# A change to a kernel

A Trainium2 kernel in Tile for eight cores. Each change is traced through the code before it is run; then its result is given, and at the end why.

## The inputs

From the reference program:

~~~python
D_MODEL = 1024
BATCH = 1
SEQ = 2048
DEPTH = 1
W_A = D_MODEL // 2
CONV_A_WIDTH = 31
DIFF_HEAD_DIM = 64
N_DIFF_HEADS = 4
W_B = N_DIFF_HEADS * 2 * DIFF_HEAD_DIM
W_C = D_MODEL // 2
CONV_C_WIDTH = 3
N_BRANCH = 3
Q_BLOCK = 128
NORM_EPS = 1e-6
SUBLN_EPS = 1e-5
SPLIT_SIZES = (W_A, W_A, W_A,
               W_B, W_B, W_B, W_B,
               W_C, W_C, W_C, W_C,
               N_BRANCH * D_MODEL)
N_IN = sum(SPLIT_SIZES)
SPLIT_IDX = tuple(int(i) for i in np.cumsum(SPLIT_SIZES)[:-1])
kernel_name = "hybrid_conformer_diffattn_shortconv_gated"
_drawn_inputs = setup_float32
def setup_float32(seed: int = 0) -> dict:
    key = jax.random.key(0)
    ks = jax.random.split(key, 20)
    f32 = jnp.float32
    nrm = lambda k, shape, scale: jax.random.normal(k, shape, f32) * scale
    return {
        "x": jax.random.normal(ks[0], (BATCH, SEQ, D_MODEL), f32),
        "norm_g": 1.0 + nrm(ks[1], (DEPTH, D_MODEL), 0.05),
        "w_in": nrm(ks[2], (DEPTH, D_MODEL, N_IN), D_MODEL ** -0.5),
        "gate_b": nrm(ks[3], (DEPTH, N_BRANCH * D_MODEL), 0.02),
        "conv_a_w": nrm(ks[4], (DEPTH, CONV_A_WIDTH, W_A), CONV_A_WIDTH ** -0.5),
        "conv_a_b": nrm(ks[5], (DEPTH, W_A), 0.02),
        "ln_a_g": 1.0 + nrm(ks[6], (DEPTH, W_A), 0.05),
        "ln_a_b": nrm(ks[7], (DEPTH, W_A), 0.02),
        "w_a_out": nrm(ks[8], (DEPTH, W_A, D_MODEL), W_A ** -0.5),
        "lam_q1": nrm(ks[9], (DEPTH, DIFF_HEAD_DIM), 0.1),
        "lam_k1": nrm(ks[10], (DEPTH, DIFF_HEAD_DIM), 0.1),
        "lam_q2": nrm(ks[11], (DEPTH, DIFF_HEAD_DIM), 0.1),
        "lam_k2": nrm(ks[12], (DEPTH, DIFF_HEAD_DIM), 0.1),
        "subln_g": 1.0 + nrm(ks[13], (DEPTH, 2 * DIFF_HEAD_DIM), 0.05),
        "w_b_out": nrm(ks[14], (DEPTH, W_B, D_MODEL), W_B ** -0.5),
        "conv_c_w": nrm(ks[15], (DEPTH, CONV_C_WIDTH, W_C), CONV_C_WIDTH ** -0.5),
        "w_c_out": nrm(ks[16], (DEPTH, W_C, D_MODEL), W_C ** -0.5),
        "w_o": nrm(ks[17], (DEPTH, D_MODEL, D_MODEL), D_MODEL ** -0.5),
        "final_g": 1.0 + nrm(ks[18], (D_MODEL,), 0.05),
    }
def setup_float32(seed=0):
    import zlib
    import numpy as np
    out = dict(_drawn_inputs(seed))
    spreads = {}
    factors = {'gate_b': 8.0,
     'conv_a_b': 8.0,
     'ln_a_g': 5.205,
     'ln_a_b': 24.757,
     'lam_q1': 30.025,
     'lam_k1': 44.299,
     'lam_k2': 34.584,
     'subln_g': 4.714,
     'lam_q2': 8.0}
    for name, (base, spread) in spreads.items():
        noise = np.random.default_rng([zlib.crc32(name.encode()), seed]).standard_normal(out[name].shape)
        drawn = base * np.exp(spread * noise) if base else spread * noise
        out[name] = __import__('jax').numpy.asarray(drawn.astype(out[name].dtype))
    for name, factor in factors.items():
        out[name] = (out[name] * factor).astype(out[name].dtype)
    return out
def setup_inputs():
    return {k: jnp.asarray(v).astype(jnp.bfloat16) for k, v in setup_float32(0).items()}
~~~

## The kernel

This version passes the check below.

~~~python
from concourse import mybir
import concourse.bass as bass
from concourse.masks import make_identity
BF = mybir.dt.bfloat16
F32 = mybir.dt.float32
AX = mybir.AxisListType
AF = mybir.ActivationFunctionType
ALU = mybir.AluOpType
NEG = -1.0e30
G = [list(range(8))]
SHARD = ("core_a", "core_b", "hbm")
PE_ = mybir.EngineType.PE
ACT_ = mybir.EngineType.Activation
DVE_ = mybir.EngineType.DVE
DEPTH = 3
FILL = 41
def input_shard_spec():
    return {
        "x": (None, SHARD, None),
        "conv_a_w": (None, None, SHARD),
    }
def kernel(tc, ins, outs):
    nc = tc.nc
    with (
        tc.sbuf_pool(name="const", bufs=1) as cp,
        tc.sbuf_pool(name="wseg", bufs=7) as wp,
        tc.sbuf_pool(name="tmp", bufs=2) as tp,
        tc.sbuf_pool(name="tmpa", bufs=4) as ta,
        tc.sbuf_pool(name="pexp", bufs=4) as xp,
        tc.psum_pool(name="pmm", bufs=2) as pmm,
        tc.psum_pool(name="ps1", bufs=1) as ps1,
        tc.psum_pool(name="ps2", bufs=2) as ps2,
        tc.psum_pool(name="po", bufs=2) as pop,
        tc.sbuf_pool(name="shared", bufs=1) as sp,
        tc.sbuf_pool(name="evp", bufs=2) as ep,
    ):
        steps = body(tc, nc, ins, outs[0], cp, wp, tp, ta, xp, pmm, ps1, ps2, pop, sp, ep)
        with tc.manual_schedule(engines={PE_, DVE_, ACT_}):
            next(steps)
        with tc.manual_schedule(engines={PE_}):
            env = next(steps)
        with tc.manual_schedule(engines={PE_, DVE_, ACT_}):
            finish_t1(tc, env)
def body(tc, nc, ins, out, cp, wp, tp, ta, xp, pmm, ps1, ps2, pop, sp, ep):
    V, S, P, T = nc.vector, nc.scalar, nc.gpsimd, nc.tensor
    xt = cp.tile([128, 2, 1024], BF, name="xt")
    nc.sync.dma_start(out=xt[:, 0, :], in_=ins["x"][0, 0:128, :])
    ng = cp.tile([128, 8], BF, name="ng")
    nc.scalar.dma_start(out=ng[:], in_=ins["norm_g"].rearrange("o (p k) -> p (o k)", k=8))
    nc.sync.dma_start(out=xt[:, 1, :], in_=ins["x"][0, 128:256, :])
    loads = []
    def after(i, j):
        tc.add_manual_dep(i.ins, j.ins.name, mybir.DependencyInfo(mybir.DependencyClass.Sync, mybir.DependencyReason.DATA), reason="order")
    def load(o, i):
        ld = nc.sync.dma_start(out=o, in_=i).ins
        if len(loads) >= DEPTH:
            tc.add_manual_dep(ld, loads[-DEPTH].name, mybir.DependencyInfo(mybir.DependencyClass.Sync, mybir.DependencyReason.DATA), reason="bounded prefetch")
        loads.append(ld)
    def load_seg(s):
        w = wp.tile([128, 8, 512], BF, name="wseg")
        src = ins["w_in"][0, :, s * 512:(s + 1) * 512].rearrange("(p k) c -> p k c", k=8)
        for h in range(2):
            load(w[:, 4 * h:4 * h + 4], src[:, 4 * h:4 * h + 4])
        return w
    def load_out(n):
        w = wp.tile([128, 4, 1024], BF, name="wseg")
        pat = "(b p) d -> p b d" if n == "w_b_out" else "(p b) d -> p b d"
        src = ins[n][0].rearrange(pat, b=4)
        for h in range(2):
            load(w[:, 2 * h:2 * h + 2], src[:, 2 * h:2 * h + 2])
        return w
    segs = {}
    for s in (3, 4, 5, 1, 0):
        segs[s] = load_seg(s)
    mhalf = cp.tile([128, 1], F32, name="mhalf")
    P.memset(mhalf[:], -0.5)
    warm = cp.tile([128, 1], F32, name="warm")
    S.activation(warm[:], mhalf[:], AF.Exp)
    ident = cp.tile([128, 128], BF, name="ident")
    P.memset(ident[:], 0.0)
    identd = P.affine_select(out=ident[:], in_=ident[:], compare_op=ALU.not_equal, fill=1.0, base=0, pattern=[[-1, 128]], channel_multiplier=1)
    QT = cp.tile([65, 2048], BF, name="QT")
    KT = cp.tile([65, 2048], BF, name="KT")
    QT2 = cp.tile([128, 2048], BF, name="QT2")
    KT2 = cp.tile([128, 2048], BF, name="KT2")
    VV = cp.tile([128, 16, 129], BF, name="VV")
    wt = cp.tile([128, 512], BF, name="wt")
    V.memset(wt[:], 0.0)
    V.memset(VV[:, :, 128:129], 1.0)
    after(P.memset(KT[64:65, :], 1.0), identd)
    rx = cp.tile([128, 4, 260], BF, name="rx")
    V.memset(rx[:, :, 0:4], 0.0)
    hr = cp.tile([128, 9, 8], BF, name="hr")
    V.memset(hr[:, 0:1, :], 0.0)
    mcols = []
    for j in range(4):
        mc = cp.tile([128, 65], BF, name=f"mcol{j}")
        V.memset(mc[:], 0.0)
        mcols.append(mc)
    def rsq(o, i, pr=slice(0, 128)):
        n = i.shape[1]
        P.tensor_tensor(out=o[pr], in0=i[pr], in1=mhalf[pr].to_broadcast([pr.stop - pr.start, n]), op=ALU.pow)
    def keep_warm(n):
        wm = ps1.tile([128, 2, 512], F32, name="s1")
        for _ in range(n):
            T.matmul(wm[:, 0, :], ident[:], wt[:], start=True, stop=True)
    keep_warm(4)
    hT = cp.tile([128, 8, 256], BF, name="hT")
    hraw = sp.tile([128, 8, 256], BF, name="hraw", tag="shA")
    junk = sp.tile([128, 2, 1024], BF, name="junk", tag="shB")
    ss = cp.tile([128, 2], F32, name="ss")
    ng32 = cp.tile([128, 8], F32, name="ng32")
    V.tensor_copy(ng32[:], ng[:])
    id32 = cp.tile([128, 128], F32, name="id32")
    V.tensor_copy(id32[:], ident[:])
    S.activation(junk[:, 0, :], xt[:, 0, :], AF.Square, accum_out=ss[:, 0:1])
    pts = []
    for t in range(2):
        pt = pmm.tile([128, 8, 128], BF, name="mm")
        for k in range(8):
            T.transpose(pt[:, k, :], xt[:, t, k:1024:8], ident[:])
        pts.append(pt)
    keep_warm(3)
    for t, k in ((0, 0), (0, 4), (1, 0), (1, 4)):
        if (t, k) == (1, 0):
            for kk in range(4):
                S.activation(hraw[:, kk, 128:256], pts[1][:, kk, :], AF.Copy, scale=ng32[:, kk:kk + 1])
        else:
            V.tensor_tensor(out=hraw[:, k:k + 4, t * 128:(t + 1) * 128], in0=pts[t][:, k:k + 4, :], in1=ng[:, k:k + 4].unsqueeze(2).to_broadcast([128, 4, 128]), op=ALU.mult)
    S.activation(junk[:, 1, :], xt[:, 1, :], AF.Square, accum_out=ss[:, 1:2])
    rs = cp.tile([128, 2], F32, name="rs")
    V.tensor_scalar(out=rs[:], in0=ss[:], scalar1=1.0 / 1024, scalar2=1e-6, op0=ALU.mult, op1=ALU.add)
    rsq(rs, rs)
    rsb = []
    for t in range(2):
        rb = tp.tile([128, 128], F32, name="rb")
        P.tensor_copy(rb[:], rs[:, t:t + 1].to_broadcast([128, 128]))
        rsb.append(rb)
    pair = cp.tile([128, 2, 64], F32, name="pair")
    for n in range(2):
        P.tensor_tensor(out=pair[:, n, :], in0=id32[:, 0:64], in1=id32[:, 64:128], op=ALU.add)
    def proj(ps, w, cols, rhs=None):
        for k in range(8):
            T.matmul(ps, w[:, k, cols], hT[:, k, :] if rhs is None else hT[:, k, rhs], start=(k == 0), stop=(k == 7))
    def blk(b):
        return slice(b, 512, 4)
    qs = sp.tile([128, 4, 256], BF, name="qs", tag="shC")
    ks = sp.tile([128, 4, 256], BF, name="ks", tag="shD")
    vs = sp.tile([128, 2, 8, 128], BF, name="vs", tag="shB")
    rsp = ps1.tile([128, 2, 512], F32, name="s1")
    rsf = cp.tile([128, 256], F32, name="rsf")
    for s, dst in ((3, qs), (4, ks)):
        if s == 3:
            pss = [pmm.tile([128, 2, 256], F32, name="mm") for _ in range(2)]
        else:
            pss = [ps2.tile([128, 2, 256], F32, name="s2", tag="s2") for _ in range(2)]
        for kh in (0, 4):
            if s == 3 and kh == 4:
                for t in range(2):
                    T.matmul(rsp[:, 0, t * 128:(t + 1) * 128], rsb[t][:], id32[:], start=True, stop=True)
                S.copy(rsf[:], rsp[:, 0, 0:256])
            for b in range(4):
                for k in range(kh, kh + 4):
                    T.matmul(pss[b // 2][:, b % 2, :], segs[s][:, k, blk(b)], hraw[:, k, :], start=(k == 0 and b % 2 == 0), stop=(k == 7), skip_group_check=True)
        for b2 in range(2):
            V.tensor_tensor(out=dst[:, b2 * 2:b2 * 2 + 2, :], in0=pss[b2][:], in1=rsf[:].unsqueeze(1).to_broadcast([128, 2, 256]), op=ALU.mult)
        hh = slice(0, 4) if s == 3 else slice(4, 8)
        V.tensor_tensor(out=hT[:, hh, :], in0=hraw[:, hh, :], in1=rsf[:].unsqueeze(1).to_broadcast([128, 4, 256]), op=ALU.mult)
    for t in range(2):
        ps = pmm.tile([128, 512], F32, name="mm")
        for k in range(8):
            T.matmul(ps[:], hraw[:, k, t * 128:(t + 1) * 128], segs[5][:, k, :], start=(k == 0), stop=(k == 7))
        S.activation(vs[:, t, 0:8:2, :], ps[:].rearrange("p (h e) -> p h e", h=4), AF.Copy, scale=rs[:, t:t + 1])
        last_v = V.tensor_copy(vs[:, t, 1:8:2, :], vs[:, t, 0:8:2, :])
    with tc.collective(replica_groups=G, shared_outs=[QT[0:64, :], KT[0:64, :], QT2[64:128, :], KT2[64:128, :], VV[:, :, 0:128]], sems=5) as cc:
        i0 = cc.remote_dma_broadcast_einops(QT[0:64, :].rearrange("p (r t) -> p r t", r=8), qs[:], remote_sem=cc.sems[0], rearrange="R (S c) b t -> S (b c) R t", sizes={"c": 16})
        i3 = cc.remote_dma_broadcast_einops(QT2[64:128, :].rearrange("p (r t) -> p r t", r=8), qs[:], remote_sem=cc.sems[3], rearrange="R (S c) b t -> S (b c) R t", sizes={"c": 16})
        i1 = cc.remote_dma_broadcast_einops(KT[0:64, :].rearrange("p (r t) -> p r t", r=8), ks[:], remote_sem=cc.sems[1], rearrange="R (S c) b t -> S (b c) R t", sizes={"c": 16})
        i4 = cc.remote_dma_broadcast_einops(KT2[64:128, :].rearrange("p (r t) -> p r t", r=8), ks[:], remote_sem=cc.sems[4], rearrange="R (S c) b t -> S (b c) R t", sizes={"c": 16})
        i2 = cc.remote_dma_broadcast_einops(VV[:, :, 0:128], vs[:].rearrange("p t s e -> p t (s e)"), remote_sem=cc.sems[2], rearrange="R p t (S e) -> S p (R t) e")
        cc.wait_inc(cc.sems[0], i0, acquire=[QT[0:64, :]])
        cc.wait_inc(cc.sems[1], i1, acquire=[KT[0:64, :]])
        cc.wait_inc(cc.sems[3], i3, acquire=[QT2[64:128, :]])
        cc.wait_inc(cc.sems[4], i4, acquire=[KT2[64:128, :]])
        cc.wait_inc(cc.sems[2], i2, acquire=[VV[:, :, 0:128]])
    par = cp.tile([128, 48], F32, name="par")
    hgb = cp.tile([128, 24], F32, name="hgb")
    maskq = cp.tile([128, 128], BF, name="maskq")
    P.memset(maskq[:], 0.0)
    P.affine_select(out=maskq[:], in_=maskq[:], compare_op=ALU.is_ge, fill=NEG, base=0, pattern=[[-1, 128]], channel_multiplier=1)
    maskk = cp.tile([128, 128], BF, name="maskk")
    P.memset(maskk[:], 0.0)
    P.affine_select(out=maskk[:], in_=maskk[:], compare_op=ALU.is_ge, fill=NEG, base=0, pattern=[[1, 128]], channel_multiplier=-1)
    onesm = cp.tile([128, 128], BF, name="onesm")
    V.memset(onesm[:], 1.0 / 512.0)
    negid = cp.tile([128, 128], BF, name="negid")
    V.tensor_scalar(out=negid[:], in0=ident[:], scalar1=-1.0, scalar2=None, op0=ALU.mult)
    yield
    for s in (8, 9):
        segs[s] = load_seg(s)
    par16 = cp.tile([128, 48], BF, name="par16")
    lamv = cp.tile([128, 4, 64], BF, name="lamv")
    sg = cp.tile([128, 128], BF, name="sg")
    fg = cp.tile([128, 1024], BF, name="fg")
    nc.sync.dma_start(out=par16[:, 24:28], in_=ins["conv_a_b"].rearrange("o (p b) -> p (o b)", b=4))
    nc.sync.dma_start(out=par16[:, 28:32], in_=ins["ln_a_g"].rearrange("o (p b) -> p (o b)", b=4))
    nc.sync.dma_start(out=par16[:, 32:36], in_=ins["ln_a_b"].rearrange("o (p b) -> p (o b)", b=4))
    nc.sync.dma_start(out=par16[:, 36:48].rearrange("p (k b) -> p k b", b=4), in_=ins["conv_c_w"][0].rearrange("k (p b) -> p k b", b=4))
    nc.sync.dma_start(out=par16[:, 0:24].rearrange("p (i b) -> p i b", b=4), in_=ins["gate_b"][0].rearrange("(i p b) -> p i b", b=4, p=128))
    for j, n in enumerate(("lam_q1", "lam_k1", "lam_q2", "lam_k2")):
        nc.sync.dma_start(out=lamv[:, j, :], in_=ins[n][0, :].partition_broadcast(128))
    nc.sync.dma_start(out=sg[:], in_=ins["subln_g"][0, :].partition_broadcast(128))
    Wq = cp.tile([128, 40, 4], BF, name="Wq")
    P.memset(Wq[:], 0.0)
    for j in range(8):
        q0 = max(0, 9 - j)
        k0 = q0 + j - 9
        n = min(40 - q0, 31 - k0)
        nc.sync.dma_start(out=Wq[j * 16:(j + 1) * 16, q0:q0 + n, :], in_=ins["conv_a_w"][0, k0:k0 + n, :].rearrange("k (c b) -> c k b", b=4))
    pidv = nc.vector.partition_id()
    CB, LG, LB, CW = 24, 28, 32, 36
    u = sp.tile([128, 4, 8, 32], BF, name="u", tag="shE")
    for b in range(4):
        ps = pmm.tile([128, 2, 256], F32, name="mm")
        proj(ps[:, 0, :], segs[1], blk(b))
        proj(ps[:, 1, :], segs[0], blk(b))
        tg = ta.tile([128, 256], F32, name="tga", tag="tA")
        S.activation(tg[:], ps[:, 0, :], AF.Tanh, scale=0.5)
        last_u = V.scalar_tensor_tensor(out=u[:, b].rearrange("p j g -> p g j"), in0=tg[:].rearrange("p (g j) -> p g j", j=8), scalar=1.0, in1=ps[:, 1, :].rearrange("p (g j) -> p g j", j=8), op0=ALU.add, op1=ALU.mult)
    with tc.collective(replica_groups=G, shared_outs=[rx[:, b, 4:260] for b in range(4)], sems=4) as cc:
        for b in range(4):
            i0 = cc.remote_dma_broadcast_einops(rx[:, b, 4:260].rearrange("p (r g) -> p r g", r=8), u[:, b], remote_sem=cc.sems[b], rearrange="R (S c) j g -> S (j c) R g", sizes={"c": 16})
        for b in range(4):
            cc.wait_inc(cc.sems[b], i0, acquire=[rx[:, b, 4:260]])
    after(V.tensor_copy(par[:], par16[:]), last_u)
    V.tensor_scalar(out=hgb[:], in0=par[:, 0:24], scalar1=0.5, scalar2=None, op0=ALU.mult)
    E16 = cp.tile([128, 16], BF, name="E16")
    with nc.allow_low_precision("sum of a 0/1 row with a single 1"):
        V.tensor_reduce(out=E16[:], in_=ident[:].rearrange("p (j c) -> p c j", c=16), axis=AX.X, op=ALU.add)
    V.tensor_scalar(out=E16[:], in0=E16[:], scalar1=0.5, scalar2=None, op0=ALU.mult)
    Tm = cp.tile([128, 4, 5, 8, 16], BF, name="Tm")
    for b in range(4):
        for jp in range(8):
            P.tensor_tensor(out=Tm[:, b, :, jp, :], in0=E16[:].unsqueeze(1).to_broadcast([128, 5, 16]), in1=Wq[:, 7 - jp:40:8, b].unsqueeze(2).to_broadcast([128, 5, 16]), op=ALU.mult)
    pc = cp.tile([128, 4, 258], BF, name="pc")
    actc = cp.tile([128, 4, 256], BF, name="actc")
    hs = cp.tile([128, 4, 2], BF, name="hs")
    for s in (2, 11, 12, 7, 10):
        segs[s] = load_seg(s)
    fg2 = cp.tile([128, 512], BF, name="fg2")
    x2 = cp.tile([128, 2, 512], BF, name="x2")
    def load_late():
        nc.sync.dma_start(out=fg[:], in_=ins["final_g"][:].partition_broadcast(128))
        for n in range(2):
            nc.sync.dma_start(out=fg2[n * 64:(n + 1) * 64, :], in_=ins["final_g"][n * 512:(n + 1) * 512].partition_broadcast(64))
            nc.sync.dma_start(out=x2[n * 64:(n + 1) * 64], in_=ins["x"][0, 128:256, n * 512:(n + 1) * 512].rearrange("(g p) c -> p g c", g=2))
    scz = cp.tile([128, 4, 256], BF, name="scz")
    saz = cp.tile([128, 4, 8, 32], BF, name="saz")
    tgt = cp.tile([128, 24, 256], BF, name="tgt")
    ysend = cp.tile([128, 4, 8, 32], BF, name="ysend")
    yr = cp.tile([128, 4, 8, 32], BF, name="yr")
    yb = sp.tile([128, 4, 256], BF, name="yb", tag="shC")
    ycen = cp.tile([128, 4, 256], BF, name="ycen")
    ysq = sp.tile([128, 4, 256], BF, name="ysq", tag="shD")
    vln = cp.tile([128, 2], F32, name="vln")
    za = sp.tile([128, 4, 256], BF, name="za", tag="shE")
    tza = sp.tile([128, 4, 256], F32, name="tza", tag="shB")
    acta = cp.tile([128, 4, 256], BF, name="acta")
    mac = cp.tile([128, 8, 256], BF, name="mac")
    sg4 = cp.tile([128, 128], F32, name="sg4")
    gz = cp.tile([128, 2, 512], BF, name="gz")
    actbT = cp.tile([128, 4, 256], BF, name="actbT")
    mT = sp.tile([128, 8, 256], BF, name="mT", tag="shA")
    osend = cp.tile([128, 8, 128], BF, name="osend0")
    osend2 = [cp.tile([64, 8, 128], BF, name=f"osend2{t}") for t in range(2)]
    orec = [cp.tile([128, 8, 128], BF, name=f"orec{t}") for t in range(2)]
    nlam = cp.tile([128, 1], F32, name="nlam")
    tail = []
    def mm():
        if tail:
            tail.append(1)
            if len(tail) % 2:
                return ps2.tile([128, 512], F32, name="s2", tag="s2")
        return pmm.tile([128, 512], F32, name="mm", tag="mm")
    def gates(w, s):
        for b2 in range(2):
            ps = pmm.tile([128, 2, 256], F32, name="mm")
            for b in range(2):
                proj(ps[:, b, :], w, blk(b2 * 2 + b))
                if b == 0:
                    yield
            for b in range(2):
                d = s * 4 + b2 * 2 + b
                S.activation(tgt[:, d, :], ps[:, b, :], AF.Tanh, bias=hgb[:, d:d + 1], scale=0.5)
            yield
    def gates_t(w, s, t):
        tok = slice(t * 128, (t + 1) * 128)
        ps = mm()
        for b in range(4):
            proj(ps[:, b * 128:(b + 1) * 128], w, blk(b), tok)
            if b == 1:
                yield
        for b in range(4):
            d = s * 4 + b
            S.activation(tgt[:, d, tok], ps[:, b * 128:(b + 1) * 128], AF.Tanh, bias=hgb[:, d:d + 1], scale=0.5)
        yield
    def out_proj(n, act, g0):
        w = load_out(n)
        for d2 in range(4):
            ps = pmm.tile([128, 2, 256], F32, name="mm")
            for d in range(2):
                dd = d2 * 2 + d
                hf, b = dd // 4, dd % 4
                for k in range(4):
                    T.matmul(ps[:, d, :], w[:, k, hf * 512 + b:hf * 512 + 512:4], act[:, k, :], start=(k == 0), stop=(k == 3))
            gd = slice(g0 + d2 * 2, g0 + d2 * 2 + 2)
            md = mac[:, d2 * 2:d2 * 2 + 2, :]
            V.scalar_tensor_tensor(out=md, in0=tgt[:, gd, :], scalar=1.0, in1=ps[:], op0=ALU.add, op1=ALU.mult)
            yield
    def b_z(t):
        ps = mm()
        for k in range(8):
            T.matmul(ps[:], hT[:, k, t * 128:(t + 1) * 128], segs[6][:, k, :], start=(k == 0), stop=(k == 7))
            if k == 3:
                yield
        tb = ta.tile([128, 512], F32, name="tb", tag="tA")
        S.activation(tb[:], ps[:], AF.Tanh, scale=0.5)
        V.scalar_tensor_tensor(out=tb[:], in0=tb[:], scalar=1.0, in1=ps[:], op0=ALU.add, op1=ALU.mult)
        P.tensor_tensor(out=gz[:, t, :].rearrange("p (h e) -> p h e", h=4), in0=tb[:].rearrange("p (h e) -> p h e", h=4), in1=sg4[:].unsqueeze(1).to_broadcast([128, 4, 128]), op=ALU.mult)
        yield
    def a_out(t):
        w = segs["wa"]
        av_ = acta[:].rearrange("p b (j g) -> p b j g", g=32)[:, :, :, t * 16:(t + 1) * 16]
        for hf in range(2):
            ps = mm()
            for b in range(4):
                for k in range(4):
                    T.matmul(ps[:, b * 128:(b + 1) * 128].rearrange("p (j g) -> p j g", g=16), w[:, k, hf * 512 + b:hf * 512 + 512:4], av_[:, k], start=(k == 0), stop=(k == 3))
            mt = ta.tile([128, 4, 128], BF, name="mt", tag="tA")
            for b in range(4):
                V.scalar_tensor_tensor(out=mt[:, b].rearrange("p (g j) -> p j g", j=8), in0=tgt[:, hf * 4 + b, t * 128:(t + 1) * 128].rearrange("p (g j) -> p j g", j=8), scalar=1.0, in1=ps[:, b * 128:(b + 1) * 128].rearrange("p (j g) -> p j g", g=16), op0=ALU.add, op1=ALU.mult)
            md = mac[:, hf * 4:hf * 4 + 4, t * 128:(t + 1) * 128]
            V.tensor_tensor(out=md, in0=md, in1=mt[:], op=ALU.add)
            yield
    def b_out(wb, t0, n):
        tok = slice(t0, t0 + n)
        for hf in range(2):
            ps = mm()
            for b in range(4):
                for k in range(4):
                    T.matmul(ps[:, b * n:(b + 1) * n], wb[:, k, hf * 512 + b:hf * 512 + 512:4], actbT[:, k, tok], start=(k == 0), stop=(k == 3))
            mt = ta.tile([128, 4, n], BF, name="mt", tag="tA")
            V.scalar_tensor_tensor(out=mt[:], in0=tgt[:, 8 + hf * 4:12 + hf * 4, tok], scalar=1.0, in1=ps[:, 0:4 * n].rearrange("p (b t) -> p b t", b=4), op0=ALU.add, op1=ALU.mult)
            V.tensor_tensor(out=mT[:, hf * 4:hf * 4 + 4, tok], in0=mac[:, hf * 4:hf * 4 + 4, tok], in1=mt[:], op=ALU.add)
            yield
    def b_chain(t, pr=slice(0, 128)):
        ov = orec[t][pr].rearrange("p (h m) e -> p h m e", m=2)
        av = ta.tile([128, 4, 128], F32, name="av", tag="tA")
        V.scalar_tensor_tensor(out=av[pr], in0=ov[:, :, 1, :], scalar=nlam[pr], in1=ov[:, :, 0, :], op0=ALU.mult, op1=ALU.add)
        sq = ta.tile([128, 4, 128], F32, name="sq", tag="tA")
        V.tensor_scalar(out=sq[pr], in0=av[pr], scalar1=2.0 ** 65, scalar2=-(2.0 ** 65), op0=ALU.min, op1=ALU.max)
        S.activation(sq[pr], sq[pr], AF.Square, scale=2.0 ** -40)
        yield
        sr = tp.tile([128, 4], F32, name="sr")
        V.tensor_reduce(out=sr[pr], in_=sq[pr], axis=AX.X, op=ALU.add)
        sv = tp.tile([128, 4], F32, name="sv")
        V.tensor_scalar(out=sv[pr], in0=sr[pr], scalar1=1.0 / 128, scalar2=1e-5 * 2.0 ** -80, op0=ALU.mult, op1=ALU.add)
        rsq(sv, sv, pr)
        fin_ok = tp.tile([128, 4], F32, name="finok")
        V.tensor_scalar(out=fin_ok[pr], in0=sr[pr], scalar1=2.0 ** 48, scalar2=2.0 ** -40, op0=ALU.is_lt, op1=ALU.mult)
        yield
        V.tensor_tensor(out=sv[pr], in0=sv[pr], in1=fin_ok[pr], op=ALU.mult)
        ab = tp.tile([128, 4, 128], BF, name="ab")
        for h in range(4):
            V.scalar_tensor_tensor(out=ab[pr, h, :], in0=av[pr, h, :], scalar=sv[pr, h:h + 1], in1=gz[pr, t, h * 128:(h + 1) * 128], op0=ALU.mult, op1=ALU.mult)
        return ab
    def b_transpose(ab, t0, pr=slice(0, 128)):
        n = pr.stop - pr.start
        pt = pmm.tile([128, 1024], BF, name="mm", tag="mm")
        for h in range(4):
            T.transpose(pt[:, h * n:(h + 1) * n], ab[pr, h, :], ident[pr, pr])
        S.copy(actbT[:, :, t0:t0 + n], pt[:, 0:4 * n].rearrange("p (h t) -> p h t", h=4))
    def w_o(wo, t):
        tok = slice(t * 128, (t + 1) * 128)
        y = cp.tile([128, 1024], F32, name="y")
        fs = tp.tile([128, 2], F32, name="fs")
        fin = cp.tile([128, 1024], BF, name=f"fin{t}")
        pss = [mm(), mm()]
        for kh in (0, 4):
            for n in range(2):
                for k in range(kh, kh + 4):
                    T.matmul(pss[n][:], mT[:, k, tok], wo[n][:, k // 4, k % 4, :], start=(k == 0), stop=(k == 7))
                if kh == 4:
                    yn = y[:, n * 512:(n + 1) * 512]
                    V.scalar_tensor_tensor(out=yn, in0=pss[n][:], scalar=0.5, in1=xt[:, t, n * 512:(n + 1) * 512], op0=ALU.mult, op1=ALU.add)
                    S.activation(fin[:, n * 512:(n + 1) * 512], yn, AF.Square, accum_out=fs[:, n:n + 1])
                    if n == 0:
                        P.tensor_tensor(out=yn, in0=yn, in1=fg[:, 0:512], op=ALU.mult)
                yield
        fr = tp.tile([128, 1], F32, name="fr")
        V.tensor_tensor(out=fr[:], in0=fs[:, 0:1], in1=fs[:, 1:2], op=ALU.add)
        V.tensor_scalar(out=fr[:], in0=fr[:], scalar1=1.0 / 1024, scalar2=1e-6, op0=ALU.mult, op1=ALU.add)
        rsq(fr, fr)
        V.tensor_scalar(out=fin[:, 0:512], in0=y[:, 0:512], scalar1=fr[:], scalar2=None, op0=ALU.mult)
        V.scalar_tensor_tensor(out=fin[:, 512:1024], in0=y[:, 512:1024], scalar=fr[:], in1=fg[:, 512:1024], op0=ALU.mult, op1=ALU.mult)
        evs = [ep.tile([128, 8, 512], BF, name="ev") for n in range(2)]
        with tc.collective(replica_groups=G, shared_outs=[e[:] for e in evs], sems=2) as cc:
            for n in range(2):
                i0 = cc.remote_dma_broadcast_einops(evs[n][:], fin[:, n * 512:(n + 1) * 512], remote_sem=cc.sems[n], repeat="R p f -> S p R f")
            for n in range(2):
                cc.wait_inc(cc.sems[n], i0, acquire=[evs[n][:]])
        for n in range(2):
            nc.sync.dma_start(out=out[0].rearrange("(r t p) d -> p r t d", t=2, p=128)[:, :, t, n * 512:(n + 1) * 512], in_=evs[n][:])
    evB = []
    def w_o64(wo, g):
        tok = slice(128 + 64 * g, 192 + 64 * g)
        ps = mm()
        for k in range(8):
            for n in range(2):
                T.matmul(ps[n * 64:(n + 1) * 64, :], mT[:, k, tok], wo[n][:, k // 4, k % 4, :], start=(k == 0), stop=(k == 7), skip_group_check=True)
        yield
        y = ta.tile([128, 512], F32, name="y2", tag="tA")
        fs = tp.tile([128, 1], F32, name="fs2")
        fin = cp.tile([128, 512], BF, name=f"fin2{g}")
        V.scalar_tensor_tensor(out=y[:], in0=ps[:], scalar=0.5, in1=x2[:, g, :], op0=ALU.mult, op1=ALU.add)
        S.activation(fin[:], y[:], AF.Square, accum_out=fs[:])
        yield
        pq = mm()
        T.matmul(pq[:, 0:1], pair[:].rearrange("p n t -> p (n t)"), fs[:], start=True, stop=True)
        fr = tp.tile([128, 1], F32, name="fr")
        V.tensor_scalar(out=fr[:], in0=pq[:, 0:1], scalar1=1.0 / 1024, scalar2=1e-6, op0=ALU.mult, op1=ALU.add)
        rsq(fr, fr)
        yield
        fi = V.scalar_tensor_tensor(out=fin[:], in0=y[:], scalar=fr[:], in1=fg2[:], op0=ALU.mult, op1=ALU.mult)
        ev = ep.tile([128, 8, 512], BF, name="ev")
        with tc.collective(replica_groups=G, shared_outs=[ev[:]], sems=1) as cc:
            i0 = cc.remote_dma_broadcast_einops(ev[:], fin[:], remote_sem=cc.sems[0], repeat="R p f -> S p R f")
            cc.wait_inc(cc.sems[0], i0, acquire=[ev[:]])
        if g == 0:
            evB.append(ev)
            return
        for e, gg, n in ((evB[0], 0, 0), (evB[0], 0, 1), (ev, 1, 0), (ev, 1, 1)):
            st = nc.sync.dma_start(out=out[0].rearrange("(r t p) d -> p r t d", t=4, p=64)[:, :, 2 + gg, n * 512:(n + 1) * 512], in_=e[n * 64:(n + 1) * 64])
            if gg == 0:
                after(st, fi)
    def filler():
        for b in range(4):
            ps = pmm.tile([128, 2, 256], F32, name="mm")
            proj(ps[:, 0, :], segs[8], blk(b))
            yield
            proj(ps[:, 1, :], segs[9], blk(b))
            ccs = ta.tile([128, 256], F32, name="ccs", tag="tA")
            S.copy(ccs[:], ps[:, 0, :])
            V.tensor_tensor(out=pc[:, b, 2:258], in0=ccs[:], in1=ps[:, 1, :], op=ALU.mult)
            yield
        P.tensor_copy(hs[:], pc[:, :, 256:258])
        with tc.collective(replica_groups=G, shared_outs=[hr[:, 1:9, :]], sems=1) as cc:
            i0 = cc.remote_dma_broadcast_einops(hr[:, 1:9, :], hs[:].rearrange("p b t -> p (b t)"), remote_sem=cc.sems[0], repeat="R p f -> S p R f")
            cc.wait_inc(cc.sems[0], i0, acquire=[hr[:, 1:9, :]])
        for b2 in range(2):
            ps = pmm.tile([128, 2, 256], F32, name="mm")
            for b in range(2):
                proj(ps[:, b, :], segs[2], blk(b2 * 2 + b))
                if b == 0:
                    yield
            tz2 = ta.tile([128, 2, 256], F32, name="tz2", tag="tA")
            S.activation(tz2[:], ps[:], AF.Tanh, scale=0.5)
            for b in range(2):
                V.scalar_tensor_tensor(out=saz[:, b2 * 2 + b].rearrange("p j g -> p g j"), in0=tz2[:, b].rearrange("p (g j) -> p g j", j=8), scalar=1.0, in1=ps[:, b].rearrange("p (g j) -> p g j", j=8), op0=ALU.add, op1=ALU.mult)
            yield
        w0, w1 = segs[11], segs[12]
        yield from gates(w0, 0)
        for b2 in range(2):
            ps = pmm.tile([128, 2, 256], F32, name="mm")
            for b in range(2):
                bb = b2 * 2 + b
                for m in range(5):
                    T.matmul(ps[:, b, :], Tm[:, bb, m].rearrange("p j c -> p (j c)"), rx[:, bb, m:m + 256], start=(m == 0), stop=(m == 4))
            S.copy(ysend[:, b2 * 2:b2 * 2 + 2].rearrange("p b r g -> p b (r g)"), ps[:])
            yield
        with tc.collective(replica_groups=G, shared_outs=[yr[:, b] for b in range(4)], sems=4) as cc:
            for b in range(4):
                i0 = cc.remote_dma_broadcast_einops(yr[:, b], ysend[:, b], remote_sem=cc.sems[b], rearrange="R (j c) S g -> S (R c) j g", sizes={"c": 16})
            for b in range(4):
                cc.wait_inc(cc.sems[b], i0, acquire=[yr[:, b]])
        w4 = load_seg(15)
        yield from gates(w1, 1)
        w5 = load_seg(16)
        V.tensor_copy(pc[:, :, 0:2], hr[:, bass.ds(pidv, 1), :].rearrange("p o (b t) -> p (o b) t", t=2))
        for b in range(4):
            cv = ta.tile([128, 256], F32, name="cv", tag="tA")
            S.activation(cv[:], pc[:, b, 0:256], AF.Copy, scale=par[:, CW + b:CW + 1 + b])
            for k in (1, 2):
                V.scalar_tensor_tensor(out=cv[:], in0=pc[:, b, k:k + 256], scalar=par[:, CW + 4 * k + b:CW + 1 + 4 * k + b], in1=cv[:], op0=ALU.mult, op1=ALU.add)
            ps = pmm.tile([128, 2, 256], F32, name="mm")
            proj(ps[:, 0, :], segs[7], blk(b))
            yield
            proj(ps[:, 1, :], segs[10], blk(b))
            tz = ta.tile([128, 256], F32, name="tz", tag="tA")
            S.activation(tz[:], ps[:, 1, :], AF.Tanh, scale=0.5)
            V.scalar_tensor_tensor(out=scz[:, b, :], in0=tz[:], scalar=1.0, in1=ps[:, 1, :], op0=ALU.add, op1=ALU.mult)
            V.tensor_tensor(out=cv[:], in0=cv[:], in1=ps[:, 0, :], op=ALU.mult)
            V.scalar_tensor_tensor(out=actc[:, b, :], in0=cv[:], scalar=0.5, in1=scz[:, b, :], op0=ALU.mult, op1=ALU.mult)
            yield
        yrf = yr[:].rearrange("p b j g -> p b (j g)")
        for b in range(4):
            S.activation(yb[:, b, :], yrf[:, b, :], AF.Identity, bias=par[:, CB + b:CB + 1 + b])
        it = gates(w4, 4)
        yield next(it)
        pst = pmm.tile([128, 512], F32, name="mm")
        for b in range(4):
            T.matmul(pst[:, 0:256], onesm[:], yb[:, b, :], start=(b == 0), stop=(b == 3))
        V.tensor_tensor(out=ycen[:], in0=yb[:], in1=pst[:, 0:256].unsqueeze(1).to_broadcast([128, 4, 256]), op=ALU.subtract)
        S.activation(ysq[:], ycen[:], AF.Square)
        yield from it
        pvr = pmm.tile([128, 512], F32, name="mm")
        for t in range(2):
            for b in range(4):
                T.matmul(pvr[:, t:t + 1], ysq[:, b, t * 128:(t + 1) * 128], onesm[:, 0:1], start=(b == 0), stop=(b == 3))
        V.tensor_scalar(out=vln[:], in0=pvr[:, 0:2], scalar1=1e-6, scalar2=None, op0=ALU.add)
        rsq(vln, vln)
        rbs = []
        for t in range(2):
            rb = tp.tile([128, 128], F32, name="rb")
            P.tensor_copy(rb[:], vln[:, t:t + 1].to_broadcast([128, 128]))
            rbs.append(rb)
        it = gates(w5, 5)
        yield next(it)
        yield next(it)
        prl = pmm.tile([128, 512], F32, name="mm")
        for t in range(2):
            T.matmul(prl[:, t * 128:(t + 1) * 128], rbs[t][:], id32[:], start=True, stop=True)
        V.tensor_tensor(out=ycen[:], in0=ycen[:], in1=prl[:, 0:256].unsqueeze(1).to_broadcast([128, 4, 256]), op=ALU.mult)
        for b in range(4):
            S.activation(za[:, b, :], ycen[:, b, :], AF.Identity, bias=par[:, LB + b:LB + 1 + b], scale=par[:, LG + b:LG + 1 + b])
        S.activation(tza[:], za[:], AF.Tanh, scale=0.5)
        V.scalar_tensor_tensor(out=tza[:], in0=tza[:], scalar=1.0, in1=za[:], op0=ALU.add, op1=ALU.mult)
        last_a = V.scalar_tensor_tensor(out=acta[:], in0=tza[:], scalar=0.25, in1=saz[:].rearrange("p b j g -> p b (j g)"), op0=ALU.mult, op1=ALU.mult)
        yield from it
        yield from out_proj("w_c_out", actc, 16)
        lp = cp.tile([128, 2, 64], F32, name="lp")
        lpi = V.tensor_tensor(out=lp[:], in0=lamv[:, 0:4:2, :], in1=lamv[:, 1:4:2, :], op=ALU.mult)
        ls = cp.tile([128, 2], F32, name="ls")
        after(lpi, last_a)
        V.tensor_reduce(out=ls[:], in_=lp[:], axis=AX.X, op=ALU.add)
        le = cp.tile([128, 2], F32, name="le")
        S.activation(le[:], ls[:], AF.Exp)
        V.tensor_tensor(out=nlam[:], in0=le[:, 1:2], in1=le[:, 0:1], op=ALU.subtract)
        V.tensor_scalar(out=nlam[:], in0=nlam[:], scalar1=-0.2, scalar2=None, op0=ALU.add)
        after(V.tensor_scalar(out=sg4[:], in0=sg[:], scalar1=0.4, scalar2=None, op0=ALU.mult), last_a)
        segs[6] = load_seg(6)
        yield from b_z(0)
        wa = load_out("w_a_out")
        segs["wa"] = wa
        yield from a_out(0)
        load_late()
        segs[13], segs[14] = load_seg(13), load_seg(14)
        segs["wb"] = load_out("w_b_out")
        for n in range(2):
            w = wp.tile([128, 2, 4, 512], BF, name="wseg")
            for hf in range(2):
                load(w[:, hf], ins["w_o"][0, hf * 512:(hf + 1) * 512, n * 512:(n + 1) * 512].rearrange("(p b) c -> p b c", b=4))
            wo.append(w)
        ch0 = b_chain(0)
        next(ch0)
        next(ch0)
        ab0 = last(ch0)
        yield from gates_t(segs[13], 2, 0)
        yield from gates_t(segs[14], 3, 0)
        b_transpose(ab0, 0)
        yield
        yield from b_out(segs["wb"], 0, 128)
        yield from w_o(wo, 0)
        yield from b_z(1)
        yield from a_out(1)
        ab1 = last(b_chain(1, slice(0, 64)))
        b_transpose(ab1, 128, slice(0, 64))
        yield
    def last(g):
        try:
            while True:
                next(g)
        except StopIteration as e:
            return e.value
    wo = []
    fl = filler()
    steps = [0, 0]
    def fill_even():
        steps[0] += 1
        while steps[1] * 50 < steps[0] * FILL:
            next(fl, None)
            steps[1] += 1
    def fill(n=1):
        for _ in range(n):
            next(fl, None)
    chunks = [[0, 2, 4, 6], [8, 10, 12, 14], [1, 3, 5, 7], [9, 11, 13, 15]]
    def pass1(c):
        for j, i in enumerate(chunks[c]):
            ng_ = (i + 8) // 8
            mx = tp.tile([128, 2], F32, name="mx")
            for g in range(ng_):
                t = min(8, i + 1 - 8 * g)
                kb0 = 8 * g
                s1 = ps1.tile([128, 2, 512], F32, name="s1")
                qa = QT[0:64, i * 128:(i + 1) * 128]
                qb = QT2[64:128, i * 128:(i + 1) * 128]
                last = (g == ng_ - 1)
                h = (t + 1) // 2
                dst = mx[:, g:g + 1] if ng_ == 2 else mcols[j][:, 64:65]
                if t == 1:
                    T.matmul(s1[:, 0, 0:128], qa, KT[0:64, kb0 * 128:(kb0 + 1) * 128], start=True, stop=False)
                    T.matmul(s1[:, 0, 0:128], ident[:], maskq[:], start=False, stop=True)
                    V.tensor_reduce(out=dst, in_=s1[:, 0, 0:128], axis=AX.X, op=ALU.max)
                else:
                    k1 = kb0 + t - h
                    T.matmul(s1[:, 0, 0:h * 128], qa, KT[0:64, kb0 * 128:(kb0 + h) * 128], start=True, stop=True)
                    T.matmul(s1[:, 1, 0:h * 128], qb, KT2[64:128, k1 * 128:(k1 + h) * 128], start=True, stop=not last)
                    if last:
                        T.matmul(s1[:, 1, (h - 1) * 128:h * 128], ident[:], maskq[:], start=False, stop=True)
                    V.tensor_reduce(out=dst, in_=s1[:, :, 0:h * 128], axis=AX.XY, op=ALU.max)
                yield
            if ng_ == 2:
                V.tensor_reduce(out=mcols[j][:, 64:65], in_=mx[:], axis=AX.X, op=ALU.max)
        yield
        pm = pmm.tile([128, 512], F32, name="mm")
        for j in range(4):
            T.matmul(pm[0:65, j * 128:(j + 1) * 128], mcols[j][:], negid[:], start=True, stop=True)
        i = chunks[c][0]
        S.copy(QT[64:65, :].rearrange("p (i t) -> p i t", t=128)[:, i:i + 7:2, :], pm[64:65, :].rearrange("p (i t) -> p i t", t=128))
        yield
    p1s = [pass1(c) for c in range(4)]
    for _ in p1s[0]:
        fill(2)
    for _ in range(4):
        next(p1s[1])
        fill()
    plan = [[1] * 6, [2] * 6 + [3] * 10, [], []]
    QV = QT[:].rearrange("p (i t) -> p i t", t=128)
    for c in range(4):
        oa = pop.tile([128, 2, 129], F32, name="o")
        ob = pop.tile([128, 2, 129], F32, name="o")
        ot = [oa[:, 0, :], oa[:, 1, :], ob[:, 0, :], ob[:, 1, :]]
        if c < 2:
            tiles, w, h = chunks[c], 128, 0
        else:
            tiles, w, h = chunks[2] + chunks[3], 64, (c - 2) * 64
        nb, per = len(tiles), 128 // w
        nkb = tiles[-1] + 1
        prev = None
        def pv(pe, kb, j0):
            for p in range(j0 // per, 4):
                j = max(j0, p * per)
                sub = (j - p * per) * w
                T.matmul(ot[p][sub:128, :], pe[:, j * w:(p + 1) * 128], VV[:, kb, :], start=(kb == 0 and p % 2 == 0), stop=(kb == tiles[p * per + per - 1]), skip_group_check=True)
        done1 = 0
        for kb in range(nkb):
            j0 = sum(1 for i in tiles if i < kb)
            s2 = ps2.tile([128, nb, w], F32, name="s2", tag="s2")
            diag = kb == tiles[j0]
            T.matmul(s2[:, j0:nb, :], KT[:, kb * 128:(kb + 1) * 128], QV[:, tiles[j0]:tiles[-1] + 1:2, h:h + w], start=True, stop=not diag)
            if diag:
                T.matmul(s2[:, j0, :], ident[:], maskk[:, h:h + w], start=False, stop=True)
            pe = xp.tile([128, 512], BF, name="pe")
            S.activation(pe[:, j0 * w:512], s2[:, j0:nb, :], AF.Exp, scale=0.125)
            fill_even()
            want = -(-(kb + 1) * len(plan[c]) // nkb)
            while done1 < want:
                next(p1s[plan[c][done1]], None)
                done1 += 1
            if prev is not None:
                pv(*prev)
            prev = (pe, kb, j0)
        fill_even()
        pv(*prev)
        if c == 0:
            for _ in p1s[1]:
                pass
        if c == 1:
            for q in (2, 3):
                for _ in p1s[q]:
                    pass
        for x, ox in enumerate((oa, ob)):
            rl = tp.tile([128, 2], F32, name="rl")
            V.reciprocal(rl[:], ox[:, :, 128])
            for m in range(per):
                pr = slice(m * w, (m + 1) * w)
                if c < 2:
                    od = osend[:, c * 4 + x * 2:c * 4 + x * 2 + 2, :]
                else:
                    od = osend2[c - 2][:, x * 4 + m:x * 4 + 4:2, :]
                if (x + m) % 2 == 0:
                    for z in range(2):
                        S.activation(od[:, z, :], ox[pr, z, 0:128], AF.Copy, scale=rl[pr, z:z + 1])
                else:
                    V.tensor_tensor(out=od, in0=ox[pr, :, 0:128], in1=rl[pr].unsqueeze(2).to_broadcast([w, 2, 128]), op=ALU.mult)
        if c > 0:
            src, dst = (osend[:], orec[0][:]) if c == 1 else (osend2[c - 2][:], orec[1][h:h + 64])
            with tc.collective(replica_groups=G, shared_outs=[dst], sems=1) as cc:
                i0 = cc.remote_dma_broadcast_einops(dst, src, remote_sem=cc.sems[0], rearrange="R p S e -> S p R e")
                cc.wait_inc(cc.sems[0], i0, acquire=[dst])
    for _ in fl:
        pass
    tail.append(1)
    yield dict(locals())
def finish_t1(tc, e):
    gates_t, b_chain, b_out, w64, segs, wo, keep_warm = (e[n] for n in ("gates_t", "b_chain", "b_out", "w_o64", "segs", "wo", "keep_warm"))
    run = lambda g: [None for _ in g]
    pr = slice(64, 128)
    ch = b_chain(1, pr)
    run(gates_t(segs[13], 2, 1))
    run(gates_t(segs[14], 3, 1))
    bo = b_out(segs["wb"], 128, 64)
    next(ch)
    next(bo)
    next(ch)
    next(bo)
    ab = e["last"](ch)
    wb_, wc = w64(wo, 0), w64(wo, 1)
    next(wb_)
    keep_warm(3)
    e["b_transpose"](ab, 192, pr)
    next(wb_)
    bo = b_out(segs["wb"], 192, 64)
    next(bo)
    next(wb_)
    next(bo)
    run(wb_)
    run(wc)
~~~

## The check

Each version is built for the chip and then run in the instruction-level simulator with its race detector on. The run must end, and the outputs must be finite and agree with the reference within bounds. A version can fail by a data race, a semaphore race, a deadlock, NaN or inf, wrong values, a read of memory that it has not written, or a refusal by the build. The simulator fills memory that was never written with NaN and refuses most reads of bytes that still belong to an earlier tile. Tile gives a tile its slot at its first write; tiles of one tag take their slots in the order in which the code first writes them, while other ready work may be reordered; a deadlock over slots is found when the kernel is built.

## Change 1, to the kernel above

~~~diff
--- before.py
+++ after.py
@@ -13,7 +13,7 @@
 ACT_ = mybir.EngineType.Activation
 DVE_ = mybir.EngineType.DVE
 DEPTH = 3
-FILL = 41
+RATE = [53, 53, 53, 15]
 def input_shard_spec():
     return {
         "x": (None, SHARD, None),
@@ -443,6 +443,7 @@
             st = nc.sync.dma_start(out=out[0].rearrange("(r t p) d -> p r t d", t=4, p=64)[:, :, 2 + gg, n * 512:(n + 1) * 512], in_=e[n * 64:(n + 1) * 64])
             if gg == 0:
                 after(st, fi)
+    sent = [0, 0, 0]
     def filler():
         for b in range(4):
             ps = pmm.tile([128, 2, 256], F32, name="mm")
@@ -561,6 +562,7 @@
             for hf in range(2):
                 load(w[:, hf], ins["w_o"][0, hf * 512:(hf + 1) * 512, n * 512:(n + 1) * 512].rearrange("(p b) c -> p b c", b=4))
             wo.append(w)
+        assert sent[0]
         ch0 = b_chain(0)
         next(ch0)
         next(ch0)
@@ -572,8 +574,12 @@
         yield from b_out(segs["wb"], 0, 128)
         yield from w_o(wo, 0)
         yield from b_z(1)
+        while not sent[1]:
+            yield
         yield from a_out(1)
         ab1 = last(b_chain(1, slice(0, 64)))
+        for _ in range(2):
+            yield
         b_transpose(ab1, 128, slice(0, 64))
         yield
     def last(g):
@@ -585,9 +591,9 @@
     wo = []
     fl = filler()
     steps = [0, 0]
-    def fill_even():
-        steps[0] += 1
-        while steps[1] * 50 < steps[0] * FILL:
+    def fill_even(c):
+        steps[0] += RATE[c]
+        while steps[1] * 50 < steps[0]:
             next(fl, None)
             steps[1] += 1
     def fill(n=1):
@@ -662,7 +668,7 @@
                 T.matmul(s2[:, j0, :], ident[:], maskk[:, h:h + w], start=False, stop=True)
             pe = xp.tile([128, 512], BF, name="pe")
             S.activation(pe[:, j0 * w:512], s2[:, j0:nb, :], AF.Exp, scale=0.125)
-            fill_even()
+            fill_even(c)
             want = -(-(kb + 1) * len(plan[c]) // nkb)
             while done1 < want:
                 next(p1s[plan[c][done1]], None)
@@ -670,7 +676,7 @@
             if prev is not None:
                 pv(*prev)
             prev = (pe, kb, j0)
-        fill_even()
+        fill_even(c)
         pv(*prev)
         if c == 0:
             for _ in p1s[1]:
@@ -698,6 +704,7 @@
             with tc.collective(replica_groups=G, shared_outs=[dst], sems=1) as cc:
                 i0 = cc.remote_dma_broadcast_einops(dst, src, remote_sem=cc.sems[0], rearrange="R p S e -> S p R e")
                 cc.wait_inc(cc.sems[0], i0, acquire=[dst])
+            sent[c - 1] = 1
     for _ in fl:
         pass
     tail.append(1)
~~~

### Trace

1. Hunks in order.
 - `FILL = 41` becomes `RATE = [53, 53, 53, 15]`: the rate at which `next(fl)` is called per key block, by chunk `c`.
 - `sent = [0, 0, 0]`: a Python list, build time only.
 - `assert sent[0]` before `ch0 = b_chain(0)`, which reads `orec[0]`.
 - `while not sent[1]: yield` before `a_out(1)`, and two bare yields between `b_chain(1, slice(0, 64))`, which reads `orec[1]`, and its `b_transpose` (tag `mm`).
 - `fill_even(c)` adds `RATE[c]`; both call sites pass `c`.
 - `sent[c - 1] = 1` after each attention send collective.
 No tile, tag, semaphore or shape changes. What moves is where filler instructions stand among the attention instructions, and PE follows code order in this phase.

2. Calls before the attention loop. `pass1(0)` has tiles 0, 2, 4, 6 with `ng_` = 1, so it gives 4 + 2 = 6 yields, and `fill(2)` makes 12 calls. Four more `fill()` follow: 16. With 53: c=0 has `nkb` 7 and 8 fill calls, sum 424, `steps[1]` = 9 (8·50 < 424). c=1 has 16 calls, sum 1272, 26 steps. c=2 has `nkb` 16, 17 calls, sum 2173, 44 steps. c=3 adds 17·15 = 255, sum 2428, 49 steps. Total filler calls at the ends of c=0..3: 25, 42, 60, 65.

3. Filler yields: projection 8/9 gives 8; segs[2] 4 (12); gates 0: 4 (16); Tm convolution 2 (18); gates 1: 4 (22); conv C 8 (30); gates 4: 4 (34); gates 5: 4 (38); `out_proj` 4 (42); `b_z(0)` 2 (44); `a_out(0)` 2 (46). The assert runs in call 47.

4. Can the assert fire, or `b_chain(0)` be traced before `orec[0]` has a writer? Call 47 falls in c=2, because c=1 ends at 42. `sent[0]` is set with c=1, after `dst = orec[0][:]` was given to the collective and acquired. The reads come after their writer in code, so the dependency is recorded.

5. After 46: `gates_t` twice 47–50, `b_transpose` and a yield 51, `b_out` 52–53. In `w_o` the yield sits inside `for n`, so it gives 4: 54–57. `b_z(1)` 58–59. Call 60 meets `while not sent[1]` while c=2 is still emitting (the `fill_even` after the loop), so it yields once. Call 61 is in c=3, where `sent[1]` = 1. `a_out(1)` gives 61–62, call 63 runs `b_chain(1, 0:64)`, 63 and 64 are the two bare yields, 65 holds `b_transpose`.

6. Does `b_chain(1, slice(0, 64))` read filled bytes? c=2 has `h` = 0, so its collective writes `orec[1][0:64]` and `wait_inc` acquires them before `sent[1]` is set. Rows 64:128 are read only in `finish_t1`, after c=3. Covered. The `while` cannot spin for ever either: it yields each time, and by the final `for _ in fl` the flag is set.

7. PSUM slots of tag `mm` (2 bufs) are the main hazard, since PE is in code order and `pass1` also takes an `mm` tile for `pm`. If `pm` landed inside `w_o`, whose `pss` holds both slots over several yields, PE would wait on a tile whose later matmuls stand behind it. `w_o` runs at calls 54–57, all in c=2, while all `pass1` generators are exhausted by the end of c=1 (`for q in (2, 3)`). That cycle is absent.

8. The remaining `pm` placements. Chunk 1: 4 of its 10 nexts were made beforehand; `plan[0]` reaches the sixth at kb=5, where the sum is 318, 7 steps, call 23. One conv C tile is half written there; `pm` takes the other slot, whose old tile (gates 1) has its ACT readers already issued, and call 24 finishes the open tile. Chunk 2: sixth next at kb=4 of c=1, sum 689, 14 steps, call 30; call 30 completed its tile, so nothing is open. Call 31 opens a gates tile and call 32 needs `pst` beside it: slots run old, `pm`, gates, `pst`, which fits two. Chunk 3: tenth next at kb=14, sum 1219, 25 steps, call 41; `out_proj` tiles close before each yield. No open pair is crossed by `pm`.

9. In c=2 and c=3 attention uses `s2` and `o`; the filler's `mm()` still uses `pmm` since `tail` is empty until after the drain. `b_transpose` at call 65 takes an `mm` slot freed by the readers of `a_out(1)`. In c=3, step 49 comes when 15·16 carries the sum to 2413 > 2400, at kb=15, so the transpose is before the last `pv`. Its input depends on c=2's collective, not on c=3's output, so PE does not wait on itself.

10. Earlier PE waits across cores: `b_transpose(ab0)` moves into c=2. It waits for `orec[0]`, which needs each core's c=1 send. That send depends on c=1 matmuls, which stand earlier on PE everywhere. No core must pass c=2 to send it, so no cross-core cycle.

11. `w_o`'s collective (call 58) is now traced before c=2's `orec[1]` collective. Its `fin` depends on `mT`, `fg`, `xt` and rs values, none derived from c=2. `evs` are the first two `ev` tiles, as before, and `w_o64` takes later ones after the output DMA. The order in each tag `tA`, `ab`, `sr`, `sv`, `fr`, `wseg` within filler and then `finish_t1` is unaltered. `pe`, `rl` and `mx` are not used by filler.

12. Weights: loads keep their filler order, and PE consumes them in that order, so `wseg` slot reuse is not altered. All five late loads stay in call 47.

13. Names: `sent` is bound in `body` before any filler step runs; `sent[c - 1]` covers indices 0..2 for c=1..3. `RATE` has four entries for c=0..3. `FILL` has no remaining use.

14. Weighing: no step found an unwritten read, a slot cycle or a changed value. The riskiest access is `b_chain(1, slice(0, 64))` on `orec[1]`, closed by `while not sent[1]: yield`; the riskiest slot use is `pss` in `w_o`, closed by the exhaustion of `pass1` in c=1. The forecast is a pass, with some doubt left for scheduler ordering that the printed lines do not show.

Verdict before the run: it passes the check (chance of passing: 89 in 100).

### Result

The version passed the check.

## Why change 1 passed

A near version read memory that it had not written, or went out of bounds:

~~~text
concourse.bass_interp.WorkerFailure: Worker process crashed during simulation: 1 (exit code 1), 2 (exit code 1), 3 (exit code 1), 4 (exit code 1), 6 (exit code 1), 7 (exit code 1), 8 (exit code 1)
Worker 1 raised RuntimeError: Attempt to read data for sbuf tensor gz_564 (id: 86) accessed memory that's uninitialized
(The other workers' errors are in this exception's `raised`, and on stderr.)
~~~

From that version to this one:

~~~diff
--- before.py
+++ after.py
@@ -14,5 +14,5 @@
 DVE_ = mybir.EngineType.DVE
 DEPTH = 3
-RATE = [50, 50, 50, 16]
+RATE = [53, 53, 53, 15]
 def input_shard_spec():
     return {
@@ -444,4 +444,5 @@
             if gg == 0:
                 after(st, fi)
+    sent = [0, 0, 0]
     def filler():
         for b in range(4):
@@ -562,4 +563,5 @@
                 load(w[:, hf], ins["w_o"][0, hf * 512:(hf + 1) * 512, n * 512:(n + 1) * 512].rearrange("(p b) c -> p b c", b=4))
             wo.append(w)
+        assert sent[0]
         ch0 = b_chain(0)
         next(ch0)
@@ -572,7 +574,11 @@
         yield from b_out(segs["wb"], 0, 128)
         yield from w_o(wo, 0)
+        yield from b_z(1)
+        while not sent[1]:
+            yield
+        yield from a_out(1)
         ab1 = last(b_chain(1, slice(0, 64)))
-        yield from b_z(1)
-        yield from a_out(1)
+        for _ in range(2):
+            yield
         b_transpose(ab1, 128, slice(0, 64))
         yield
@@ -699,4 +705,5 @@
                 i0 = cc.remote_dma_broadcast_einops(dst, src, remote_sem=cc.sems[0], rearrange="R p S e -> S p R e")
                 cc.wait_inc(cc.sems[0], i0, acquire=[dst])
+            sent[c - 1] = 1
     for _ in fl:
         pass
~~~

The easiest place to break was `b_chain(1, slice(0, 64))`. It reads `gz[pr, t, h * 128:(h + 1) * 128]` with t = 1, and `gz[:, 1, :]` is written only by `b_z(1)`. In the passing version `yield from b_z(1)` fills calls 58–59 and `b_chain` runs in call 63, so the writer stands first in code and Tile records the dependency.

The near version put `ab1 = last(b_chain(1, slice(0, 64)))` ahead of `yield from b_z(1)`. Its message names `gz_564` as uninitialized, which fits this read. The deciding rule is read off the code and the message: a tile region must have its writer traced before its reader.

Another input, `orec[1][0:64]`, is acquired by the c=2 collective. Its `cc.wait_inc` executes nothing by itself: accesses of that buffer that come later in code wait for the count, earlier ones do not. `while not sent[1]: yield` keeps `b_chain` from being traced before that collective. At these rates c=2 ends at call 60. Without the loop `b_chain` would fall at call 62, still in c=3, so the loop is a guard that costs one call (recounted, not run). In the near version, with 50 and 16, `b_chain(1)` falls at call 58, the first of c=3, so `orec[1]` was already covered and `gz` is what remained.

On a chip. No chip run of this version is shown, and a pass in the simulator leaves that open.

The trace in hindsight. The forecast was right. Steps 5 and 6 decided it: the call count places `b_z(1)` at 58–59 and `b_chain` at 63, after the c=2 send. Recounting the call totals 25, 42, 60, 65, the `pm` placements at calls 23, 30 and 41, and step 49 at sum 2413 confirms them. The gap is in step 6, which tests `orec[1]` and leaves out `gz`, the operand the near version read too early; step 5 lists the order that protects it without drawing that out. The pass settles, for the checker, the doubt in step 14 about scheduler ordering.

To carry over. When a change moves a generator step among others, list every operand of the moved reader, not only the one the new guard names, and find each one's writer earlier in code order.
